# A change to a kernel

A Trainium2 kernel in raw Bass. Each change is traced through the code before it is run; then its result is given, and at the end why.

## The inputs

From the reference program:

~~~python
D_MODEL = 1024
BATCH = 1
SEQ = 4096
DEPTH = 1
HEAD_DIM = 64
SB_WIDTH = D_MODEL // 2
SB_HEADS = SB_WIDTH // HEAD_DIM
LRU_WIDTH = D_MODEL // 4
LRU_BLOCKS = LRU_WIDTH // HEAD_DIM
XA_WIDTH = D_MODEL // 4
XA_HEADS = XA_WIDTH // HEAD_DIM
D_MIX = SB_WIDTH + LRU_WIDTH + XA_WIDTH
N_MEM = 256
CONV_WIDTH = 4
LRU_C = 8.0
Q_BLOCK = 128
EPS = 1e-6
IN_SPLITS = (SB_WIDTH, SB_WIDTH, SB_WIDTH, SB_WIDTH, LRU_WIDTH, LRU_WIDTH, XA_WIDTH, XA_WIDTH)
D_IN = 4 * SB_WIDTH + 2 * LRU_WIDTH + 2 * XA_WIDTH
kernel_name = 'hymba_style_stickbreak_rglru_memxattn'
_drawn_inputs = setup_inputs
def setup_inputs(seed: int = 0) -> dict:
    key = jax.random.key(seed)
    ks = jax.random.split(key, 20)
    f32 = jnp.float32
    def gain(k, shape):
        return 1.0 + 0.02 * jax.random.normal(k, shape, f32)
    u = jax.random.uniform(ks[12], (DEPTH, LRU_WIDTH), f32, minval=0.9, maxval=0.999)
    a0 = u ** (1.0 / LRU_C)
    return {
        'x': jax.random.normal(ks[0], (BATCH, SEQ, D_MODEL), f32),
        'mem': jax.random.normal(ks[1], (BATCH, N_MEM, D_MODEL), f32),
        'norm_g': gain(ks[2], (DEPTH, D_MODEL)),
        'w_in': jax.random.normal(ks[3], (DEPTH, D_MODEL, D_IN), f32) * D_MODEL ** -0.5,
        'sb_q_g': gain(ks[4], (DEPTH, HEAD_DIM)),
        'sb_k_g': gain(ks[5], (DEPTH, HEAD_DIM)),
        'conv_w': jax.random.normal(ks[6], (DEPTH, CONV_WIDTH, LRU_WIDTH), f32) * CONV_WIDTH ** -0.5,
        'conv_b': 0.01 * jax.random.normal(ks[7], (DEPTH, LRU_WIDTH), f32),
        'w_rg': jax.random.normal(ks[8], (DEPTH, LRU_BLOCKS, HEAD_DIM, HEAD_DIM), f32) * HEAD_DIM ** -0.5,
        'b_rg': 0.01 * jax.random.normal(ks[9], (DEPTH, LRU_WIDTH), f32),
        'w_ig': jax.random.normal(ks[10], (DEPTH, LRU_BLOCKS, HEAD_DIM, HEAD_DIM), f32) * HEAD_DIM ** -0.5,
        'b_ig': 0.01 * jax.random.normal(ks[11], (DEPTH, LRU_WIDTH), f32),
        'lru_lambda': jnp.log(a0) - jnp.log1p(-a0),
        'xa_q_g': gain(ks[13], (DEPTH, HEAD_DIM)),
        'xa_k_g': gain(ks[14], (DEPTH, HEAD_DIM)),
        'mem_g': gain(ks[15], (DEPTH, D_MODEL)),
        'w_mem_kv': jax.random.normal(ks[16], (DEPTH, D_MODEL, 2 * XA_WIDTH), f32) * D_MODEL ** -0.5,
        'w_out': jax.random.normal(ks[17], (DEPTH, D_MIX, D_MODEL), f32) * D_MIX ** -0.5,
    }
def setup_inputs(seed=0):
    import zlib
    import numpy as np
    out = dict(_drawn_inputs(seed))
    spreads = {}
    factors = {'norm_g': 5.681,
     'sb_q_g': 8.0,
     'sb_k_g': 8.0,
     'conv_b': 12.635,
     'b_rg': 64.0,
     'b_ig': 64.0,
     'xa_q_g': 8.0,
     'xa_k_g': 8.0,
     'mem_g': 8.0}
    for name, (base, spread) in spreads.items():
        noise = np.random.default_rng([zlib.crc32(name.encode()), seed]).standard_normal(out[name].shape)
        drawn = base * np.exp(spread * noise) if base else spread * noise
        out[name] = __import__('jax').numpy.asarray(drawn.astype(out[name].dtype))
    for name, factor in factors.items():
        out[name] = (out[name] * factor).astype(out[name].dtype)
    return out
~~~

## The kernel

This version passes the check below. Parts that the changes do not touch are left out, as marked.

~~~python
from contextlib import ExitStack
import numpy as np
import concourse.bass as bass
from concourse import mybir
F32 = mybir.dt.float32
F16 = mybir.dt.float16
BF16 = mybir.dt.bfloat16
I32 = mybir.dt.int32
U32 = mybir.dt.uint32
ALU = mybir.AluOpType
ACT = mybir.ActivationFunctionType
AX = mybir.AxisListType
RMAX = bass.bass_isa.ReduceOp.max
P = 128
EPS = 1e-6
TOP = 2.0 ** 14
# ... lines 17 to 20 left out
LRU_C = 8.0
def hybrid_layer(nc, x, mem, norm_g, w_in, sb_q_g, sb_k_g, conv_w, conv_b, w_rg, b_rg, w_ig, b_ig,
                 lru_lambda, xa_q_g, xa_k_g, mem_g, w_mem_kv, w_out, out):
    S, D = x.shape[1], x.shape[2]
    NT = S // P
    KD = D // P
    GC = 512
    HD = sb_q_g.shape[1]
    HS = D // 2 // HD
    HX = D // 4 // HD
    NM = mem.shape[1]
    MT = NM // P
    LW = conv_w.shape[2]
    LH = LW // P
    TAPS = conv_w.shape[1]
    ZSCALE = HD ** -0.5
    HW = 2 * P
    SEG = HW + 1
    HB = HS // 2
    G_Q, G_K, G_V, G_SG, G_LRU, G_XA = range(6)
    ORDER = [G_Q, G_K, G_XA, G_LRU, G_SG, G_V]
    OC = D // GC
    x_t = x[0].rearrange("(t p) d -> t p d", p=P)
# ... lines 44 to 46 left out
    w_kv_v = w_mem_kv[0].rearrange("(k p) n -> p k n", p=P)
    mem_v = mem[0].rearrange("(m p) d -> p m d", p=P)
# ... lines 49 to 54 left out
    with ctx:
        def sb(name, shape, dt=F32):
            return ctx.enter_context(nc.sbuf_tensor(name, shape, dt))
        def sem(name):
            return ctx.enter_context(nc.semaphore(name))
        w_pair = sb("w_pair", [P, 6, 2, KD, GC], F16)
        wo_pair = sb("wo_pair", [P, OC, 2, KD, GC], F16)
        fail_g = sb("fail_and_take", [P, HS * SEG + HS * HW])
# ... lines 63 to 65 left out
        xy = sb("xy", [P, D])
# ... lines 67 to 69 left out
        y_hi = sb("y_hi", [P, KD, P], F16)
        y_lo = sb("y_lo", [P, KD, P], F16)
        q_raw = sb("q_raw", [P, HS, HD])
        k_raw = sb("k_raw", [P, HS, HD])
        xq_raw = sb("xq_raw", [P, HX, HD])
# ... lines 75 to 82 left out
        squares = turned[:, 0, :, :].rearrange("p c t -> p (c t)").bitcast(F32)
        mk_t = sb("mk_t", [P, HX // 2, NM])
        mv_sb = sb("mv_sb", [P, MT, HX * HD])
# ... lines 86 to 91 left out
        beta = rec_g
        h_sb = sb("h_sb", [P, LH, P])
        ident = sb("ident", [P, P])
# ... lines 95 to 101 left out
        gxk = sb("gxk", [P, 1])
# ... lines 103 to 106 left out
        lam = sb("lam", [P, LH])
        rate = sb("rate", [P, LH])
        tiny = sb("tiny", [P, 6, LH])
        mhalf_c = sb("mhalf_c", [P, 1])
# ... lines 111 to 115 left out
        g_scaled = sb("g_scaled", [P, 2, KD])
# ... lines 117 to 122 stand in the diff
        left = sb("left", [P, HS])
# ... lines 124 to 134 left out
        stage = [wo_pair[:, 0].rearrange("p a k n -> p (a k n)").bitcast(F32),
                 wo_pair[:, 1].rearrange("p a k n -> p (a k n)").bitcast(F32),
                 fail_g[:, 0:KD * GC]]
        stage = [s.rearrange("p (k n) -> p k n", n=GC) for s in stage]
        kv_raw = w_pair[:, G_V].rearrange("p a k n -> p (a k n)").bitcast(F32).rearrange("p (k n) -> p k n", n=GC)
        mem_area = w_pair[:, G_SG].rearrange("p a k n -> p (a k n)").bitcast(F32)
# ... lines 141 to 146 stand in the diff
        TURN = bank[4:6]
        SMALL = bank[6]
# ... lines 149 to 160 left out
        x_loaded = sem("x_loaded")
        res_loaded = sem("res_loaded")
# ... lines 163 to 168 stand in the diff
        zeroed = sem("zeroed")
        ident_zero = sem("ident_zero")
        const_made = sem("const_made")
# ... lines 172 to 174 left out
        w_hi = sem("w_hi")
        w_lo = sem("w_lo")
        w_step = sem("w_step")
        lam_abs = sem("lam_abs")
        lam_exp = sem("lam_exp")
        lam_step = sem("lam_step")
        lam_done = sem("lam_done")
        fail_ones = sem("fail_ones")
        m_sq = sem("m_sq")
        m_mid = sem("m_mid")
        m_rs = sem("m_rs")
        m_scaled = sem("m_scaled")
        m_turned = sem("m_turned")
        m_evac = sem("m_evac")
        m_kv = sem("m_kv")
        m_kv_sq = sem("m_kv_sq")
        m_kv_sum = sem("m_kv_sum")
        m_kv_norm = sem("m_kv_norm")
        m_k_turned = sem("m_k_turned")
        m_done = sem("m_done")
        passed = sem("passed")
        alone = ("Pool", "SP")
        def have(eng, signal, tile, each=1, short=0, ahead_of_loop=False):
            if not isinstance(tile, int) or tile >= 0:
                eng.wait_ge(signal, each * (tile + 1) - short)
                if ahead_of_loop or (not isinstance(tile, int) and eng.engine.name in alone):
                    eng.sem_inc(passed, 1)
# ... lines 202 to 233 left out
        CH = 6 + OC
        consts = [0]
# ... lines 236 to 252 stand in the diff
                sp.dma_start(dst[tile], src).then_inc(kept[name], 16)
            def body(n, p):
                X, A, B, C = stages(n)
                q = 1 - p
                if C:
                    sp.dma_start(x_res[:, :], x_t[n - 2]).then_inc(res_loaded, 16)
# ... lines 259 to 265 left out
                if X and not (isinstance(n, int) and n < 0):
# ... lines 267 to 282 stand in the diff
                                 (carry[:, 0, :], carry_kept[i]), (x_res[:, :], out_t[i])):
                    sp.dma_start(dst, src).then_inc(far_loaded, 16)
                with sp.Fori(0, n_steps) as j:
                    key = nc.s_assert_within(i - 2 - j, 0, NT - 3)
                    sp.dma_start(k_t[:, 0, :, :], k_kept[key]).then_inc(far_kv, 16)
                    sp.dma_start(v_sb[:, 0, :, :], v_kept[key]).then_inc(far_kv, 16)
                    have(sp, far["summed"], before + j)
                have(sp, far_row["result"], w)
                sp.dma_start(out_t[i], x_res[:, :]).then_inc(far_stored, 16)
# ... lines 292 to 294 left out
        def _(pool):
            pool.memset(ident[:, :], 0.0).then_inc(ident_zero, 1)
            pool.memset(rg_blocks[:, :, :], 0.0)
            pool.memset(ig_blocks[:, :, :], 0.0).then_inc(zeroed, 1)
# ... lines 299 to 303 left out
            pool.memset(conv_in[:, :, :], 0.0).then_inc(zeroed, 1)
            pool.wait_ge(zeroed, 2)
# ... lines 306 to 332 stand in the diff
                        hs = slice(half * HB, half * HB + HB)
# ... lines 334 to 338 left out
                if A:
                    have(pool, s["xq_sum"], n)
                    have(pool, s["normed"], n - 1)
                    pool.tensor_scalar(rs[:, :], ss[:, :], 1.0 / HD, EPS, ALU.mult, ALU.add).then_inc(s["rs_mid"], 1)
# ... lines 343 to 348 stand in the diff
                    pool.tensor_tensor(in_g[:, :, :], in_g[:, :, :], xc[:, :, :], ALU.mult).then_inc(s["ui_done"], 1)
                    have(pool, s["beta_done"], n - 1)
                    have(pool, s["ui_done"], n - 1)
                    pool.tensor_tensor(in_g[:, :, :], in_g[:, :, :], beta[:, :, :], ALU.mult).then_inc(s["u_done"], 1)
                if X:
                    have(pool, s["x_sq"], n + 1)
                    have(pool, s["x_scaled"], n)
                    pool.tensor_scalar(rs_x[:, :], ss_x[:, :], 1.0 / D / XTOP ** 2, EPS / XTOP ** 2, ALU.mult, ALU.add
# ... lines 357 to 362 stand in the diff
        @block.scalar
        def _(act):
            loads = [(g_in[:, :], norm_g[0].rearrange("(k p) -> p k", p=P)),
# ... lines 366 to 369 left out
            for h in range(LH):
                loads.append((cw[:, h, :], conv_w[0, :, h * P:(h + 1) * P].rearrange("j p -> p j")))
# ... lines 372 to 377 stand in the diff
            for dst, src in ((rg_blocks, w_rg), (ig_blocks, w_ig)):
                for b in range(LW // HD):
                    r = (b % 2) * HD
# ... lines 381 to 416 stand in the diff
                                          ACT.Copy, scale=WTOP)
                last.then_inc(signal, 1)
# ... lines 419 to 424 stand in the diff
                    act.activation(k_t[:, q, :, :], TURN[1][:, :].rearrange("p (c t) -> p c t", t=P), ACT.Copy,
# ... lines 426 to 438 stand in the diff
                        hs = slice(half * HB + odd, half * HB + HB, 2)
# ... lines 440 to 443 left out
                if B:
                    if isinstance(n, int) and n == 1:
                        act.wait_ge(fail_ones, 1)
                    sigmoids(0)
                if A:
                    have(act, proj_done[1], n)
                    have(act, s["q_sum"], n)
                    act.activation(k_raw[:, :, :], PROJ[1][:, :].rearrange("p (h d) -> p h d", d=HD), ACT.Copy,
# ... lines 452 to 457 stand in the diff
                    have(act, proj_done[2], n)
# ... lines 459 to 461 left out
                    act.activation(xq_raw[:, :, :], PROJ[0][:, 0:HX * HD].rearrange("p (h d) -> p h d", d=HD), ACT.Copy,
                                   scale=u)
# ... lines 464 to 469 stand in the diff
                    for g, (dst, bias) in enumerate(((rec_g, brg), (in_g, big))):
                        for h in range(LH):
                            at = (g * LH + h) * P
# ... lines 473 to 480 left out
                if B:
# ... lines 482 to 491 left out
                    for h in range(HX):
# ... lines 493 to 500 stand in the diff
                    act.activation(squares.bitcast(BF16), xy[:, :], ACT.Square, accum_out=ss_x[:, :]
                                   ).then_inc(s["x_sq"], 1)
                if A:
                    have(act, proj_done[3], n)
                    u = unscale[:, G_LRU:G_LRU + 1]
# ... lines 506 to 511 stand in the diff
                    if X:
                        have(act, s["x_sq"], n + 1)
# ... lines 514 to 524 stand in the diff
                    have(act, proj_done[5], n)
                    have(act, s["heads1"], n - 1)
                    have_dma(act, kept["v"], n - 1)
                    act.activation(v_sb[:, p, 0, :], PROJ[1][:, :], ACT.Copy, scale=VDOWN).then_inc(s["v_hi"], 1)
# ... lines 529 to 532 left out
                if X:
                    have(act, s["turned_x"], n + 1)
                    for b in range(2):
# ... lines 536 to 541 stand in the diff
                    u = before + j
# ... lines 543 to 553 left out
                               ).then_inc(far_row["hi"], 1)
# ... lines 555 to 585 stand in the diff
                ins.then_inc(w_step, 1)
                dve.wait_ge(w_step, w_count[0])
            def chunk_top(c):
# ... lines 589 to 594 stand in the diff
                    dve.wait_ge(w_top_all, c)
                dve.tensor_reduce(w_max[:, :], row_max[:, :], AX.X, ALU.max, apply_absolute_value=True).then_inc(w_top, 1)
            def chunk_factor(c):
                dve.wait_ge(w_top_all, c + 1)
                w_next(dve.tensor_scalar(w_exp[:, :], w_max_all[:, :], 1e-30, None, ALU.max))
                w_next(dve.tensor_scalar(w_exp[:, :].bitcast(U32), w_exp[:, :].bitcast(U32), EXPONENT, None, ALU.bitwise_and))
                w_next(dve.reciprocal(w_inv[:, :], w_exp[:, :]))
                at = ORDER[c] if c < 6 else c
                undo = 1.0 / TOP / (XTOP if c < 6 else 1.0)
                if at == G_V:
                    undo /= VDOWN * WTOP
                dve.tensor_scalar(unscale[:, at:at + 1], w_exp[:, :], undo, None, ALU.mult)
                if c >= 2:
                    dve.wait_ge(w_hi, c - 1)
                if c < 6:
                    ins = dve.tensor_scalar(g_scaled[:, c % 2, :], g_in[:, :], w_inv[:, :], TOP, ALU.mult, ALU.mult)
                else:
                    ins = dve.tensor_scalar(g_scaled[:, c % 2, 0:1], w_inv[:, :], TOP, None, ALU.mult)
                ins.then_inc(w_factor, 1)
            def chunk_low(c):
                dve.wait_ge(w_hi, c + 1)
                dve.wait_ge(w_factor, c + 1)
                if c < 6:
                    g = ORDER[c]
                    for k in range(KD):
                        last = dve.scalar_tensor_tensor(w_pair[:, g, 1, k, :], stage[c % 3][:, k, :],
                                                        g_scaled[:, c % 2, k:k + 1], w_pair[:, g, 0, k, :],
                                                        ALU.mult, ALU.subtract)
                    last.then_inc(w_lo, 1)
                else:
                    flat = "p k n -> p (k n)"
                    dve.scalar_tensor_tensor(wo_pair[:, c - 6, 1].rearrange(flat), stage[2].rearrange(flat),
                                             g_scaled[:, c % 2, 0:1], wo_pair[:, c - 6, 0].rearrange(flat),
                                             ALU.mult, ALU.subtract).then_inc(w_lo, 1)
            def memory_turned(m):
                dve.wait_ge(m_turned, m + 1)
                for b in range(2):
                    last = dve.tensor_copy(mem_t[:, 4 * b:4 * b + 4, m * P:(m + 1) * P],
                                           TURN[b][:, :].rearrange("p (k t) -> p k t", t=P))
                last.then_inc(m_evac, 1)
            def memory_keys():
# ... lines 636 to 675 stand in the diff
                                                    TURN[b][:, :].rearrange("p (c t) -> p c t", t=P), WTOP,
                                                    turned[:, 0, 4 * b:4 * b + 4, :], ALU.mult, ALU.subtract)
                last.then_inc(signal, 1)
# ... lines 679 to 684 stand in the diff
                    dve.tensor_scalar(q_t[:, :, :], TURN[0][:, :].rearrange("p (c t) -> p c t", t=P), gq[:, :], None,
# ... lines 686 to 721 left out
                def silu(signal, done, src, cols, group):
                    have(dve, signal, n)
                    dve.scalar_tensor_tensor(gate[:, p, cols], src, unscale[:, group:group + 1], gate[:, p, cols],
# ... lines 725 to 734 stand in the diff
                        dve.memset(left[:, :], 0.0).then_inc(s["left_done"], 1)
# ... lines 736 to 756 left out
                if A:
                    have(dve, s["rs_done"], n)
                    for raw, at, heads in ((q_raw, 0, HS), (k_raw, HS, HS), (xq_raw, 2 * HS, HX)):
# ... lines 760 to 765 stand in the diff
                    have(dve, s["beta_steps"], n - 1, 3, 2)
                    dve.reciprocal(beta[:, :, :], beta[:, :, :]).then_inc(s["beta_steps"], 1)
                    have(dve, s["beta_steps"], n - 1, 3, 1)
# ... lines 769 to 774 stand in the diff
# ... lines 775 to 819 left out
                if X:
                    have(dve, s["x_hi_done"], n + 1)
                    for b in range(2):
# ... lines 823 to 828 stand in the diff
# ... lines 829 to 836 left out
                    dve.reciprocal(y_inv[:, :], y_exp[:, :]).then_inc(s["y_steps"], 1)
                    have(dve, s["y_steps"], n - 1, 4)
                    dve.tensor_scalar(xy[:, :], xy[:, :], y_inv[:, :], TOP, ALU.mult, ALU.mult).then_inc(s["y_scaled"], 1)
                if C:
# ... lines 841 to 846 stand in the diff
            dve.wait_ge(left_top_all, 1)
            dve.tensor_scalar(go_on[:, :], left_all[:, :], 0.0, None, ALU.is_gt).then_inc(go_on_set, 1)
            def row(i, w, before, n_steps):
                have(dve, far_loaded, w, 64)
                dve.memset(xy[:, 0:GC], 0.0).then_inc(far_row["zero"], 1)
# ... lines 852 to 893 left out
# ... lines 894 to 919 stand in the diff
                    pe.matmul(dst, hi[:, k, :], pair[:, 0, k, :], start=k == 0, stop=False)
# ... lines 921 to 923 left out
            def body(n, p):
# ... lines 925 to 927 left out
                def project(c, free):
                    if not A:
# ... lines 930 to 937 stand in the diff
                def turn(src, dst):
# ... lines 939 to 972 left out
# ... lines 973 to 982 stand in the diff
                                         mk_t[r, h // 2, :], start=True, stop=True)
# ... lines 984 to 990 left out
                if C:
# ... lines 992 to 998 left out
                    for k in range(KD):
# ... lines 1000 to 1005 stand in the diff
# ... lines 1006 to 1119 left out
~~~

## The check

Each version is built for the chip and then run in the instruction-level simulator with its race detector on. The run must end, and the outputs must be finite and agree with the reference within bounds. A version can fail by a data race, a semaphore race, a deadlock, NaN or inf, wrong values, a read of memory that it has not written, or a refusal by the build. The simulator fills memory that was never written with NaN and refuses most reads of bytes that still belong to an earlier tile. The race detector takes semaphore waits and drains, with what follows from them, as order. Queue order serves between TensorE's matmuls and transposes, except in the row-tile case below; on another engine it does not order a compute instruction's write after an earlier compute instruction's read, whatever the distance. It also counts as data races, when nothing orders them, two engines on one PSUM bank and 32-partition quadrant, reads included; two matmuls from different row tiles of one tiling mode into one bank and quadrant; and two Pool instructions in which different Q7 cores both read or both write the same 16 partitions, the cores being counted from each operand's start partition. A wait on an engine's compute instruction covers its earlier compute instructions. Most reads of SBUF or PSUM bytes last written under another tensor's name are refused, padding included.

## Change 1, to the kernel above

~~~diff
--- before.py
+++ after.py
@@ -117,6 +117,8 @@
         unscale = sb("unscale", [P, 8])
         ss = sb("ss", [P, 20])
         rs = sb("rs", [P, 20])
+        ss_m = sb("ss_m", [P, MT * HX])
+        rs_m = sb("rs_m", [P, MT * HX])
         ss_x = sb("ss_x", [P, 1])
         rs_x = sb("rs_x", [P, 1])
         carry = sb("carry", [P, 2, HS])
@@ -141,6 +143,8 @@
         mem_raw = mem_area[:, 0:MT * D].rearrange("p (m d) -> p m d", d=D)
         mem_t = mem_area[:, MT * D:2 * MT * D].rearrange("p (k m) -> p k m", m=NM)
         mem_gain = x_res[:, :]
+        mk_raw = y_hi[:, :, :].rearrange("p k t -> p (k t)").bitcast(F32)
+        mk_squares = y_lo[:, :, :].rearrange("p k t -> p (k t)").bitcast(F32)
         bank = [ctx.enter_context(nc.psum_tensor(f"bank{i}", [P, GC], F32)) for i in range(8)]
         PROJ = bank[0:2]
         SCORE = bank[2:4]
@@ -163,6 +167,7 @@
         stored = sem("stored")
         kept = {k: sem(k + "_kept") for k in ("q", "k", "v", "gate", "carry")}
         const_loaded = sem("const_loaded")
+        gain_loaded = sem("gain_loaded")
         mem_loaded = sem("mem_loaded")
         kv_loaded = sem("kv_loaded")
         stage_loaded = [sem(f"stage_loaded{i}") for i in range(3)]
@@ -236,17 +241,19 @@
         block = ctx.enter_context(nc.Block())
         @block.sync
         def _(sp):
-            sp.dma_start(xy[:, :], x_t[0]).then_inc(x_loaded, 16)
-            sp.dma_start(mem_raw, mem_v).then_inc(mem_loaded, 16)
-            sp.dma_start(mem_gain, mem_g[0:1, :].to_broadcast([P, D])).then_inc(mem_loaded, 16)
-            for c in range(CH):
+            def load_chunk(c):
                 if c >= 3:
                     sp.wait_ge(w_lo, c - 2 if c < 6 else c)
                 src = w_in_g[ORDER[c]] if c < 6 else w_out_g[c - 6]
                 st = c % 3 if c < 6 else 2
                 sp.dma_start(stage[st], src).then_inc(stage_loaded[st], 16)
-                if c == 0:
-                    sp.dma_start(kv_raw, w_kv_v).then_inc(kv_loaded, 16)
+            load_chunk(0)
+            sp.dma_start(xy[:, :], x_t[0]).then_inc(x_loaded, 16)
+            load_chunk(1)
+            load_chunk(2)
+            sp.dma_start(mem_raw, mem_v).then_inc(mem_loaded, 16)
+            sp.dma_start(mem_gain, mem_g[0:1, :].to_broadcast([P, D])).then_inc(mem_loaded, 16)
+            sp.dma_start(kv_raw, w_kv_v).then_inc(kv_loaded, 16)
             def keep(name, dst, src, tile, ready):
                 for signal in ready:
                     have(sp, signal, tile)
@@ -267,16 +274,20 @@
                     have(sp, s["turned_y"], n - 2)
                     have(sp, s["turned_x"], n)
                     sp.dma_start(xy[:, :], x_t[n + 1]).then_inc(x_loaded, 16)
+                if isinstance(n, int) and n == 0:
+                    for c in range(3, 7):
+                        load_chunk(c)
                 if A:
                     have_dma(sp, kept["gate"], n - 1)
                     have_dma(sp, kept["v"], n - 1)
                     keep("gate", gate_kept, gate[:, p, 0:GC], n, [s["gate_sb"]])
                     keep("v", v_kept, v_sb[:, p, :, :], n, [s["v_read"]])
+                if isinstance(n, int) and n == 0:
+                    load_chunk(7)
                 if C:
                     have(sp, s["out_ready"], n - 2)
                     sp.dma_start(out_t[n - 2], x_res[:, :]).then_inc(stored, 16)
                     have_dma(sp, stored, n - 2)
-            sp.wait_ge(m_scaled, MT)
             steps(sp, body)
             def row(i, w, before, n_steps):
                 for dst, src in ((q_t[:, :, :], q_kept[i]), (gate[:, 0, 0:GC], gate_kept[i]),
@@ -306,27 +317,34 @@
             pool.memset(restart[:, :].rearrange("p (h s) -> p h s", s=SEG)[:, :, HW:SEG], 1.0)
             pool.affine_select(out=ident[:, :], in_=ident[:, :], compare_op=ALU.not_equal, fill=1.0, base=0,
                                pattern=[[-1, P]], channel_multiplier=1).then_inc(const_made, 1)
-            pool.wait_ge(m_sq, MT)
-            pool.tensor_scalar(rs[:, 0:MT], ss[:, 0:MT], 1.0 / D, EPS, ALU.mult, ALU.add).then_inc(m_mid, 1)
-            pool.wait_ge(m_mid, 1)
-            pool.tensor_tensor(rs[:, 0:MT], rs[:, 0:MT], mhalf_c[:, :].to_broadcast([P, MT]), ALU.pow).then_inc(m_rs, 1)
             def chunk_max(c):
                 pool.wait_ge(w_top, c + 1)
                 if c:
                     pool.wait_ge(w_factor, c)
                 pool.partition_all_reduce(w_max_all[:, :], w_max[:, :], P, RMAX).then_inc(w_top_all, 1)
-            for c in range(CH):
-                chunk_max(c)
-                if c == 1:
+            def memory_rows():
+                pool.wait_ge(m_sq, MT)
+                pool.tensor_scalar(rs_m[:, 0:MT], ss_m[:, 0:MT], 1.0 / D, EPS, ALU.mult, ALU.add).then_inc(m_mid, 1)
+                pool.wait_ge(m_mid, 1)
+                pool.tensor_tensor(rs_m[:, 0:MT], rs_m[:, 0:MT], mhalf_c[:, :].to_broadcast([P, MT]), ALU.pow
+                                   ).then_inc(m_rs, 1)
+            def memory_heads():
+                if True:
                     pool.wait_ge(m_kv_sum, MT)
-                    pool.tensor_scalar(rs[:, 0:MT * HX], ss[:, 0:MT * HX], 1.0 / HD, EPS, ALU.mult, ALU.add).then_inc(m_mid, 1)
+                    pool.tensor_scalar(rs_m[:, :], ss_m[:, :], 1.0 / HD, EPS, ALU.mult, ALU.add).then_inc(m_mid, 1)
                     pool.wait_ge(m_mid, 2)
-                    pool.tensor_tensor(rs[:, 0:MT * HX], rs[:, 0:MT * HX], mhalf_c[:, :].to_broadcast([P, MT * HX]),
+                    pool.tensor_tensor(rs_m[:, :], rs_m[:, :], mhalf_c[:, :].to_broadcast([P, MT * HX]),
                                        ALU.pow).then_inc(m_rs, 1)
-            pool.wait_ge(w_lo, CH)
-            pool.memset(fail_g[:, 0:HS * SEG], 1.0).then_inc(fail_ones, 1)
             def body(n, p):
                 X, A, B, C = stages(n)
+                first = isinstance(n, int) and n == 0
+                if first:
+                    chunk_max(1)
+                    memory_rows()
+                    chunk_max(2)
+                    chunk_max(3)
+                    memory_heads()
+                    chunk_max(4)
                 if B:
                     for half in range(2):
                         have(pool, s[f"sig{half}"], n - 1)
@@ -343,6 +361,8 @@
                     have(pool, s["rs_mid"], n)
                     pool.tensor_tensor(rs[:, :], rs[:, :], mhalf_c[:, :].to_broadcast([P, 20]), ALU.pow
                                        ).then_inc(s["rs_done"], 1)
+                if first:
+                    chunk_max(5)
                 if B:
                     have(pool, s["gates_read"], n - 1)
                     have(pool, s["conv"], n - 1, TAPS)
@@ -357,6 +377,12 @@
                                        ).then_inc(s["x_rs_mid"], 1)
                     have(pool, s["x_rs_mid"], n + 1)
                     pool.tensor_tensor(rs_x[:, :], rs_x[:, :], mhalf_c[:, :], ALU.pow).then_inc(s["x_rs"], 1)
+                if first:
+                    chunk_max(6)
+                    chunk_max(7)
+                    pool.wait_ge(w_lo, CH)
+                    pool.memset(fail_g[:, 0:HS * SEG], 1.0).then_inc(fail_ones, 1)
+            chunk_max(0)
             steps(pool, body)
             pool.wait_ge(left_top, 1)
             pool.partition_all_reduce(left_all[:, :], left_max[:, :], P, RMAX).then_inc(left_top_all, 1)
@@ -372,6 +398,8 @@
             for dst, src in ((gq, sb_q_g), (gk, sb_k_g), (gxq, xa_q_g), (gxk, xa_k_g)):
                 for i in range(2):
                     loads.append((dst[i * HD:(i + 1) * HD, :], src[0].rearrange("(d o) -> d o", o=1)))
+            dst, src = loads.pop(0)
+            act.dma_start(dst, src, allow_slow_non_contiguous=True).then_inc(gain_loaded, 16)
             for dst, src in loads:
                 act.dma_start(dst, src, allow_slow_non_contiguous=True).then_inc(const_loaded, 16)
             act.wait_ge(zeroed, 1)
@@ -381,36 +409,32 @@
                     act.dma_start(dst[r:r + HD, b // 2, r:r + HD], src[0, b]).then_inc(const_loaded, 16)
             n_const = 16 * (len(loads) + 2 * (LW // HD))
             consts[0] = n_const
-            act.wait_ge(mem_loaded, 32)
-            for m in range(MT):
-                act.activation(mem_t[:, 0:D // NM, :].rearrange("p k m -> p (k m)"), mem_raw[:, m, :], ACT.Square,
-                               accum_out=ss[:, m:m + 1]).then_inc(m_sq, 1)
-                act.wait_ge(m_sq, m + 1)
-            act.wait_ge(lam_abs, 1)
-            act.activation(tiny[:, 1, :], tiny[:, 0, :], ACT.Exp, scale=-1.0).then_inc(lam_exp, 1)
+            def memory_rows():
+                act.wait_ge(mem_loaded, 32)
+                for m in range(MT):
+                    act.activation(mem_t[:, 0:D // NM, :].rearrange("p k m -> p (k m)"), mem_raw[:, m, :], ACT.Square,
+                                   accum_out=ss_m[:, m:m + 1]).then_inc(m_sq, 1)
+                    act.wait_ge(m_sq, m + 1)
+                act.wait_ge(lam_abs, 1)
+                act.activation(tiny[:, 1, :], tiny[:, 0, :], ACT.Exp, scale=-1.0).then_inc(lam_exp, 1)
             def memory_values(m):
+                at = slice(m * HX * HD, (m + 1) * HX * HD)
                 act.wait_ge(m_kv, m + 1)
-                act.activation(mv_sb[:, m, :], PROJ[m][:, HX * HD:2 * HX * HD], ACT.Copy)
-                act.activation(xq_raw[:, :, :] if m == 0 else q_raw[:, 0:HX, :],
-                               PROJ[m][:, 0:HX * HD].rearrange("p (h d) -> p h d", d=HD), ACT.Copy)
-                act.activation(squares[:, m * HX * HD:(m + 1) * HX * HD], PROJ[m][:, 0:HX * HD], ACT.Square
-                               ).then_inc(m_kv_sq, 1)
-            for c in range(CH):
+                act.activation(mv_sb[:, m, :], SCORE[m][:, HX * HD:2 * HX * HD], ACT.Copy)
+                act.activation(mk_raw[:, at], SCORE[m][:, 0:HX * HD], ACT.Copy)
+                act.activation(mk_squares[:, at], SCORE[m][:, 0:HX * HD], ACT.Square).then_inc(m_kv_sq, 1)
+            def chunk_high(c):
                 act.wait_ge(w_factor, c + 1)
                 if c < 6:
                     g = ORDER[c]
-                    if g == G_SG:
+                    if g in (G_SG, G_V):
                         act.wait_ge(m_kv, MT)
                     for k in range(KD):
                         last = act.activation(w_pair[:, g, 0, k, :], stage[c % 3][:, k, :], ACT.Copy,
                                               scale=g_scaled[:, c % 2, k:k + 1])
-                    last.then_inc(w_hi, 1)
                 else:
-                    act.activation(wo_pair[:, c - 6, 0], stage[2], ACT.Copy,
-                                   scale=g_scaled[:, c % 2, 0:1]).then_inc(w_hi, 1)
-                if c == 0:
-                    for m in range(MT):
-                        memory_values(m)
+                    last = act.activation(wo_pair[:, c - 6, 0], stage[2], ACT.Copy, scale=g_scaled[:, c % 2, 0:1])
+                last.then_inc(w_hi, 1)
             def turned_high(signal):
                 for b in range(2):
                     last = act.activation(turned[:, 0, 4 * b:4 * b + 4, :], TURN[b][:, :].rearrange("p (c t) -> p c t", t=P),
@@ -419,6 +443,11 @@
             def body(n, p):
                 X, A, B, C = stages(n)
                 q = 1 - p
+                first = isinstance(n, int) and n == 0
+                if first:
+                    chunk_high(0)
+                    memory_rows()
+                    chunk_high(1)
                 if B:
                     have(act, s["turned_qk"], n - 1)
                     have_dma(act, kept["k"], n - 2)
@@ -426,13 +455,13 @@
                                    scale=gk[:, :]).then_inc(s["k_evac"], 1)
                 if A:
                     have(act, proj_done[0], n)
-                    if isinstance(n, int) and n == 0:
-                        act.wait_ge(m_k_turned, MT)
                     have(act, s["x_sq"], n)
                     act.activation(q_raw[:, :, :], PROJ[0][:, :].rearrange("p (h d) -> p h d", d=HD), ACT.Copy,
                                    scale=unscale[:, G_Q:G_Q + 1])
                     act.activation(squares, PROJ[0][:, :], ACT.Square, scale=unscale[:, G_Q:G_Q + 1]
                                    ).then_inc(s["q_read"], 1)
+                if first:
+                    chunk_high(2)
                 def sigmoids(half):
                     have(act, s[f"scores{half}"], n - 1)
                     for odd in range(2):
@@ -452,6 +481,10 @@
                                    scale=unscale[:, G_K:G_K + 1])
                     act.activation(squares, PROJ[1][:, :], ACT.Square, scale=unscale[:, G_K:G_K + 1]
                                    ).then_inc(s["k_read"], 1)
+                if first:
+                    for m in range(MT):
+                        memory_values(m)
+                    chunk_high(3)
                 if B:
                     sigmoids(1)
                 if A:
@@ -464,6 +497,8 @@
                     act.activation(squares[:, 0:HX * HD], PROJ[0][:, 0:HX * HD], ACT.Square, scale=u)
                     act.activation(gate[:, p, D - HX * HD:D], PROJ[0][:, HX * HD:GC], ACT.Sigmoid, scale=u
                                    ).then_inc(s["xa_read"], 1)
+                if first:
+                    chunk_high(4)
                 if B:
                     have(act, s["gates_done"], n - 1)
                     have(act, s["h_done"], n - 2)
@@ -493,8 +528,6 @@
                         last = act.activation(probs[:, h, :], SCORE[h % 2][:, (h // 2) * NM:(h // 2 + 1) * NM], ACT.Exp,
                                               bias=neg_mx[:, h:h + 1], scale=ZSCALE, accum_out=den[:, h:h + 1])
                     last.then_inc(s["p_done"], 1)
-                    have(act, s["beta_steps"], n - 1, 3)
-                    act.activation(beta[:, :, :], beta[:, :, :], ACT.Sqrt).then_inc(s["beta_done"], 1)
                 if X:
                     have_dma(act, x_loaded, n + 1)
                     have(act, s["xq_sum"], n)
@@ -506,6 +539,8 @@
                     act.activation(lx_raw[:, :], PROJ[1][:, 0:LW], ACT.Copy, scale=u)
                     act.activation(gate[:, p, D // 2:D // 2 + LW], PROJ[1][:, LW:GC], ACT.Sigmoid, scale=u
                                    ).then_inc(s["lru_read"], 1)
+                if first:
+                    chunk_high(5)
                 def weights_high(turned_done, evac_done):
                     have(act, turned_done, n - 1)
                     have(act, s["xq_sum"], n if A else n - 1)
@@ -514,11 +549,15 @@
                     turned_high(evac_done)
                 if B:
                     weights_high(s["turned_w0"], s["w0_act"])
+                    have(act, s["beta_steps"], n - 1, 3)
+                    act.activation(beta[:, :, :], beta[:, :, :], ACT.Sqrt).then_inc(s["beta_done"], 1)
                 if A:
                     have(act, proj_done[4], n)
                     have_dma(act, kept["gate"], n - 1)
                     act.activation(gate[:, p, 0:GC], PROJ[0][:, :], ACT.Sigmoid, scale=unscale[:, G_SG:G_SG + 1]
                                    ).then_inc(s["sg_read"], 1)
+                if first:
+                    chunk_high(6)
                 if B:
                     weights_high(s["turned_w1"], s["w1_act"])
                 if A:
@@ -536,6 +575,8 @@
                         last = act.activation(x_hi[:, 4 * b:4 * b + 4, :], TURN[b][:, :].rearrange("p (k t) -> p k t", t=P),
                                               ACT.Copy)
                     last.then_inc(s["x_hi_done"], 1)
+                if first:
+                    chunk_high(7)
             steps(act, body)
             def row(i, w, before, n_steps):
                 with act.Fori(0, n_steps) as j:
@@ -555,31 +596,33 @@
             rest(act, row)
         @block.vector
         def _(dve):
-            dve.wait_ge(const_loaded, consts[0])
-            dve.scalar_tensor_tensor(tiny[:, 0, :], lam[:, :], -1.0, lam[:, :], ALU.mult, ALU.max).then_inc(lam_abs, 1)
-            dve.wait_ge(lam_exp, 1)
-            count = [0]
-            def lam_next(ins):
-                count[0] += 1
-                ins.then_inc(lam_step, 1)
-                dve.wait_ge(lam_step, count[0])
-            lam_next(dve.tensor_scalar(tiny[:, 2, :], tiny[:, 1, :], 2.0, None, ALU.add))
-            lam_next(dve.reciprocal(tiny[:, 3, :], tiny[:, 2, :]))
-            lam_next(dve.tensor_tensor(tiny[:, 2, :], tiny[:, 1, :], tiny[:, 3, :], ALU.mult))
-            lam_next(dve.tensor_tensor(tiny[:, 3, :], tiny[:, 2, :], tiny[:, 2, :], ALU.mult))
-            lam_next(dve.tensor_scalar(tiny[:, 4, :], tiny[:, 3, :], 1.0 / 19, 1.0 / 17, ALU.mult, ALU.add))
-            for odd in (15, 13, 11, 9, 7, 5, 3, 1):
-                lam_next(dve.tensor_tensor(tiny[:, 4, :], tiny[:, 4, :], tiny[:, 3, :], ALU.mult))
-                lam_next(dve.tensor_scalar(tiny[:, 4, :], tiny[:, 4, :], 1.0 / odd, None, ALU.add))
-            lam_next(dve.tensor_tensor(tiny[:, 4, :], tiny[:, 4, :], tiny[:, 2, :], ALU.mult))
-            lam_next(dve.tensor_scalar(tiny[:, 5, :], lam[:, :], -1.0, 0.0, ALU.mult, ALU.max))
-            lam_next(dve.scalar_tensor_tensor(rate[:, :], tiny[:, 4, :], 2.0, tiny[:, 5, :], ALU.mult, ALU.add))
-            dve.tensor_scalar(rate[:, :], rate[:, :], -LRU_C, None, ALU.mult).then_inc(lam_done, 1)
-            dve.wait_ge(m_rs, 1)
-            dve.wait_ge(mem_loaded, 32)
-            for m in range(MT):
-                dve.scalar_tensor_tensor(mem_raw[:, m, :], mem_raw[:, m, :], rs[:, m:m + 1], mem_gain, ALU.mult, ALU.mult
-                                         ).then_inc(m_scaled, 1)
+            def lru_rate():
+                dve.wait_ge(const_loaded, consts[0])
+                dve.scalar_tensor_tensor(tiny[:, 0, :], lam[:, :], -1.0, lam[:, :], ALU.mult, ALU.max).then_inc(lam_abs, 1)
+                dve.wait_ge(lam_exp, 1)
+                count = [0]
+                def lam_next(ins):
+                    count[0] += 1
+                    ins.then_inc(lam_step, 1)
+                    dve.wait_ge(lam_step, count[0])
+                lam_next(dve.tensor_scalar(tiny[:, 2, :], tiny[:, 1, :], 2.0, None, ALU.add))
+                lam_next(dve.reciprocal(tiny[:, 3, :], tiny[:, 2, :]))
+                lam_next(dve.tensor_tensor(tiny[:, 2, :], tiny[:, 1, :], tiny[:, 3, :], ALU.mult))
+                lam_next(dve.tensor_tensor(tiny[:, 3, :], tiny[:, 2, :], tiny[:, 2, :], ALU.mult))
+                lam_next(dve.tensor_scalar(tiny[:, 4, :], tiny[:, 3, :], 1.0 / 19, 1.0 / 17, ALU.mult, ALU.add))
+                for odd in (15, 13, 11, 9, 7, 5, 3, 1):
+                    lam_next(dve.tensor_tensor(tiny[:, 4, :], tiny[:, 4, :], tiny[:, 3, :], ALU.mult))
+                    lam_next(dve.tensor_scalar(tiny[:, 4, :], tiny[:, 4, :], 1.0 / odd, None, ALU.add))
+                lam_next(dve.tensor_tensor(tiny[:, 4, :], tiny[:, 4, :], tiny[:, 2, :], ALU.mult))
+                lam_next(dve.tensor_scalar(tiny[:, 5, :], lam[:, :], -1.0, 0.0, ALU.mult, ALU.max))
+                lam_next(dve.scalar_tensor_tensor(rate[:, :], tiny[:, 4, :], 2.0, tiny[:, 5, :], ALU.mult, ALU.add))
+                dve.tensor_scalar(rate[:, :], rate[:, :], -LRU_C, None, ALU.mult).then_inc(lam_done, 1)
+            def memory_scale():
+                dve.wait_ge(m_rs, 1)
+                dve.wait_ge(mem_loaded, 32)
+                for m in range(MT):
+                    dve.scalar_tensor_tensor(mem_raw[:, m, :], mem_raw[:, m, :], rs_m[:, m:m + 1], mem_gain,
+                                             ALU.mult, ALU.mult).then_inc(m_scaled, 1)
             w_count = [0]
             def w_next(ins):
                 w_count[0] += 1
@@ -589,6 +632,8 @@
                 st = c % 3 if c < 6 else 2
                 dve.wait_ge(stage_loaded[st], 16 * (c // 3 + 1 if c < 6 else c - 3))
                 w_next(dve.tensor_reduce(row_max[:, :], stage[st], AX.X, ALU.max, apply_absolute_value=True))
+                if c == 0:
+                    dve.wait_ge(gain_loaded, 16)
                 if c < 6:
                     w_next(dve.tensor_tensor(row_max[:, :], row_max[:, :], g_in[:, :], ALU.mult))
                 if c:
@@ -636,40 +681,20 @@
                 for m in range(MT):
                     dve.wait_ge(m_kv_sq, m + 1)
                     at = slice(m * HX * HD, (m + 1) * HX * HD)
-                    dve.tensor_reduce(ss[:, m * HX:(m + 1) * HX], squares[:, at].rearrange("p (h d) -> p h d", d=HD),
+                    dve.tensor_reduce(ss_m[:, m * HX:(m + 1) * HX], mk_squares[:, at].rearrange("p (h d) -> p h d", d=HD),
                                       AX.X, ALU.add).then_inc(m_kv_sum, 1)
             def memory_keys_norm():
                 dve.wait_ge(m_rs, 2)
+                heads = mk_raw.rearrange("p (h d) -> p h d", d=HD)
+                dve.tensor_tensor(heads, heads, rs_m[:, :].unsqueeze(2).to_broadcast([P, MT * HX, HD]), ALU.mult
+                                  ).then_inc(m_kv_norm, 1)
+            def memory_keys_turned():
+                dve.wait_ge(m_k_turned, 1)
                 for m in range(MT):
-                    raw = xq_raw[:, :, :] if m == 0 else q_raw[:, 0:HX, :]
-                    r = rs[:, m * HX:(m + 1) * HX].unsqueeze(2).to_broadcast([P, HX, HD])
-                    dve.tensor_tensor(raw, raw, r, ALU.mult).then_inc(m_kv_norm, 1)
-                for m in range(MT):
-                    dve.wait_ge(m_k_turned, MT)
-                    dve.tensor_scalar(mk_t[:, :, m * P:(m + 1) * P],
-                                      SMALL[:, m * 2 * P:(m + 1) * 2 * P].rearrange("p (c t) -> p c t", t=P),
-                                      gxk[:, :], None, ALU.mult).then_inc(m_done, 1)
-            for m in range(MT):
-                memory_turned(m)
-            chunk_top(0)
-            for c in range(CH):
-                if c + 1 < 6:
-                    if c == 1:
-                        pass
-                    chunk_factor(c)
-                    if c == 0:
-                        memory_keys()
-                    chunk_top(c + 1)
-                    chunk_low(c)
-                    if c == 1:
-                        memory_keys_norm()
-                else:
-                    chunk_factor(c)
-                    chunk_low(c)
-                    if c + 1 < CH:
-                        chunk_top(c + 1)
-            dve.wait_ge(const_made, 1)
-            dve.wait_ge(zeroed, 2)
+                    last = dve.tensor_scalar(mk_t[:, :, m * P:(m + 1) * P],
+                                             SMALL[:, m * 2 * P:(m + 1) * 2 * P].rearrange("p (c t) -> p c t", t=P),
+                                             gxk[:, :], None, ALU.mult)
+                last.then_inc(m_done, 1)
             def turned_low(signal):
                 for b in range(2):
                     last = dve.scalar_tensor_tensor(turned[:, 1, 4 * b:4 * b + 4, :],
@@ -679,6 +704,19 @@
             def body(n, p):
                 X, A, B, C = stages(n)
                 q = 1 - p
+                first = isinstance(n, int) and n == 0
+                def next_chunk(c):
+                    chunk_factor(c)
+                    if c + 1 < 6:
+                        chunk_top(c + 1)
+                    chunk_low(c)
+                    if 6 <= c + 1 < CH:
+                        chunk_top(c + 1)
+                if first:
+                    next_chunk(0)
+                    lru_rate()
+                    memory_scale()
+                    next_chunk(1)
                 if B:
                     have(dve, s["turned_qk"], n - 1)
                     have_dma(dve, kept["q"], n - 2)
@@ -725,10 +763,17 @@
                                              ALU.mult, ALU.mult).then_inc(done, 1)
                 if A:
                     head_sums(s["q_read"], s["q_sum"], 0, HS)
+                if first:
+                    next_chunk(2)
+                    for m in range(MT):
+                        memory_turned(m)
                 if B:
                     stick(0)
                 if A:
                     head_sums(s["k_read"], s["k_sum"], HS, HS)
+                if first:
+                    memory_keys()
+                    next_chunk(3)
                 if B:
                     stick(1)
                     if isinstance(n, int) and n == 1:
@@ -760,6 +805,9 @@
                         last = dve.tensor_tensor(raw[:, :, :], raw[:, :, :],
                                                  rs[:, at:at + heads].unsqueeze(2).to_broadcast([P, heads, HD]), ALU.mult)
                     last.then_inc(s["normed"], 1)
+                if first:
+                    memory_keys_norm()
+                    next_chunk(4)
                 if B:
                     have(dve, s["tanh_done"], n - 1)
                     dve.tensor_scalar(beta[:, :, :], tanh_l[:, :, :], -1.0, 1.0, ALU.mult, ALU.add).then_inc(s["beta_steps"], 1)
@@ -769,6 +817,9 @@
                     flat = "p h t -> p (h t)"
                     dve.scalar_tensor_tensor(beta[:, :, :].rearrange(flat), tanh_l[:, :, :].rearrange(flat), -2.0,
                                              beta[:, :, :].rearrange(flat), ALU.mult, ALU.mult).then_inc(s["beta_steps"], 1)
+                if first:
+                    memory_keys_turned()
+                    next_chunk(5)
                 if A:
                     silu(s["lru_read"], s["gate_l"], PROJ[1][:, LW:GC], slice(D // 2, D // 2 + LW), G_LRU)
                 if B:
@@ -823,6 +874,9 @@
                         last = dve.tensor_tensor(x_lo[:, 4 * b:4 * b + 4, :], TURN[b][:, :].rearrange("p (k t) -> p k t", t=P),
                                                  x_hi[:, 4 * b:4 * b + 4, :], ALU.subtract)
                     last.then_inc(s["x_lo_done"], 1)
+                if first:
+                    next_chunk(6)
+                    next_chunk(7)
                 if B:
                     have(dve, s["y_mixed"], n - 1)
                     dve.tensor_reduce(y_max[:, :], xy[:, :], AX.X, ALU.max, apply_absolute_value=True)\
@@ -841,6 +895,7 @@
                     have(dve, out_done[1], n - 2)
                     dve.scalar_tensor_tensor(x_res[:, GC:D], PROJ[1][:, :], y_un[:, p, 1:2], x_res[:, GC:D],
                                              ALU.mult, ALU.add).then_inc(s["out_ready"], 1)
+            chunk_top(0)
             steps(dve, body)
             dve.wait_ge(s["left_done"], NT)
             dve.tensor_reduce(left_max[:, :], left[:, :], AX.X, ALU.max).then_inc(left_top, 1)
@@ -894,26 +949,28 @@
         @block.tensor
         def _(pe):
             pe.wait_ge(const_made, 1)
-            for m in range(MT):
-                pe.wait_ge(m_scaled, m + 1)
-                if m:
-                    pe.wait_ge(m_evac, m)
-                for k in range(KD):
-                    last = pe.transpose(TURN[k // 4][:, (k % 4) * P:(k % 4 + 1) * P], mem_raw[:, m, k * P:(k + 1) * P], ident[:, :])
-                last.then_inc(m_turned, 1)
-            pe.wait_ge(kv_loaded, 16)
-            for m in range(MT):
-                pe.wait_ge(m_evac, m + 1)
-                for k in range(KD):
-                    last = pe.matmul(PROJ[m][:, :], mem_t[:, k, m * P:(m + 1) * P], kv_raw[:, k, :],
-                                     start=k == 0, stop=k == KD - 1)
-                last.then_inc(m_kv, 1)
-            for m in range(MT):
-                pe.wait_ge(m_kv_norm, m + 1)
-                raw = xq_raw if m == 0 else q_raw
-                for c in range(HX // 2):
-                    last = pe.transpose(SMALL[:, (2 * m + c) * P:(2 * m + c + 1) * P],
-                                        raw[:, 2 * c:2 * c + 2, :].rearrange("p h d -> p (h d)"), ident[:, :])
+            def memory_product():
+                for m in range(MT):
+                    pe.wait_ge(m_scaled, m + 1)
+                    if m:
+                        pe.wait_ge(m_evac, m)
+                    else:
+                        have(pe, s["x_lo_done"], 0)
+                    for k in range(KD):
+                        last = pe.transpose(TURN[k // 4][:, (k % 4) * P:(k % 4 + 1) * P], mem_raw[:, m, k * P:(k + 1) * P],
+                                            ident[:, :])
+                    last.then_inc(m_turned, 1)
+                pe.wait_ge(kv_loaded, 16)
+                for m in range(MT):
+                    pe.wait_ge(m_evac, m + 1)
+                    for k in range(KD):
+                        last = pe.matmul(SCORE[m][:, :], mem_t[:, k, m * P:(m + 1) * P], kv_raw[:, k, :],
+                                         start=k == 0, stop=k == KD - 1)
+                    last.then_inc(m_kv, 1)
+            def memory_keys_turn():
+                pe.wait_ge(m_kv_norm, 1)
+                for c in range(MT * HX // 2):
+                    last = pe.transpose(SMALL[:, c * P:(c + 1) * P], mk_raw[:, c * P:(c + 1) * P], ident[:, :])
                 last.then_inc(m_k_turned, 1)
             def pair_product(dst, hi, lo, pair, done):
                 for k in range(KD):
@@ -930,8 +987,6 @@
                         return
                     if static and n == 0:
                         pe.wait_ge(w_lo, c + 1)
-                        if c < 2:
-                            pe.wait_ge(m_done, MT)
                     for signal, tile in free:
                         have(pe, signal, tile)
                     pair_product(PROJ[c % 2][:, :], x_hi, x_lo, w_pair[:, ORDER[c]], proj_done[c])
@@ -973,10 +1028,14 @@
                 if B:
                     have(pe, s["sig0"], n - 1)
                     scores(1)
+                if static and n == 0:
+                    memory_product()
                 project(2, [(s["q_read"], n)])
                 if B:
                     have(pe, s["sig1"], n - 1)
                     have(pe, s["xqc_evac"], n - 1)
+                    if static and n == 1:
+                        pe.wait_ge(m_done, 1)
                     for h in range(HX):
                         r = slice((h % 2) * HD, (h % 2 + 1) * HD)
                         last = pe.matmul(SCORE[h % 2][:, (h // 2) * NM:(h // 2 + 1) * NM], xq_t[r, h // 2, :],
@@ -1000,6 +1059,8 @@
                         last = pe.transpose(TURN[k // 4][:, (k % 4) * P:(k % 4 + 1) * P], xy[:, k * P:(k + 1) * P], ident[:, :])
                     last.then_inc(s["turned_y"], 1)
                 project(3, [(s["k_read"], n)])
+                if static and n == 0:
+                    memory_keys_turn()
                 def turn_weights(src, signal):
                     for i in range(8):
                         last = pe.transpose(TURN[i // 4][:, (i % 4) * P:(i % 4 + 1) * P],
~~~

### Trace

1. Hunks in diff order.
 - 117, 141: new `ss_m`, `rs_m` (8 columns of fp32 each); `mk_raw` views `y_hi`, `mk_squares` views `y_lo`.
 - 163, 236, 267: `gain_loaded`; SP loads chunks 0-2 first, chunks 3-6 and 7 inside step 0; the SP wait on `m_scaled` is removed.
 - 306, 343, 357: Pool's `chunk_max`, memory statistics and the `fail_g` memset move into step 0.
 - 372-536: on ScalarE `g_in` has its own semaphore, memory values read `SCORE[m]`, and `chunk_high(0..7)` is spread over step 0; the beta Sqrt moves later.
 - 555-841: on VectorE `lru_rate`, `memory_scale`, `next_chunk(0..7)` and the key work move into step 0; waits on `const_made` and `zeroed` are removed.
 - 894-1000: on PE `memory_product`, `memory_keys_turn` and the `m_done` wait move.

2. Sizes of the views. D=1024, KD=8, HD=64, HX=4, MT=2. `y_hi` holds 8*128=1024 fp16, which is 512 fp32; keys need MT*HX*HD=512. The slices 0:256 and 256:512 fill it. `MT * HX // 2` = 4 transposes of 128 columns fill `SMALL` as 2m+c did before. Tensor names stay `y_hi` and `y_lo`, so the view reads the bytes under the name that wrote them.

3. `ss_m` and `rs_m`: can Pool's second write of `rs_m` meet VectorE's read in `memory_scale`? Pool waits `m_kv_sum` >= 2, which VectorE raises after `memory_scale`. VectorE's write of `ss_m` follows `m_kv_sq`, `m_kv`, `m_scaled`, `m_rs`, hence Pool's read. Closed both ways.

4. Removed SP wait: `x_res` holds `mem_gain` until `memory_scale` reads it. SP's `load_chunk(7)` in step 0 has `sp.wait_ge(w_lo, c)` with c=7, and the seventh `w_lo` follows `memory_scale` on VectorE. The x_res load at n=2 is therefore ordered. The removed `dve.wait_ge(zeroed, 2)` and `const_made` wait are replaced by `dve.wait_ge(w_top_all, c + 1)` at c=0, because `chunk_max(0)` stands after Pool's memsets.

5. Constants: `loads.pop(0)` removes `g_in` before `n_const` is formed, so the count matches the remaining DMAs. `chunk_top(0)` waits `gain_loaded` >= 16 before it reads `g_in`. Other constants sit behind `const_loaded` in `lru_rate`, and ScalarE follows through `lam_abs`.

6. Banks: `memory_product` writes `TURN` after `x_lo_done` >= 1, then waits `m_evac`. `SCORE` is read by ScalarE before `m_kv_sq`; PE waits `m_kv_norm` in step 0, which follows it, before any step 1 scores. `SMALL` is read by VectorE before `next_chunk(5)`, and `project(5)` waits `w_lo` >= 6. The hidden lines 939-972 may hold other SMALL writers; they are not judged.

7. Memory under w_pair: chunk 4 overwrites `mem_area` and chunk 5 overwrites `kv_raw`; both now sit behind `act.wait_ge(m_kv, MT)`, after PE's reads. Stage 2 is reloaded for c=5 at `w_lo` >= 3, for c=6 at >= 6, for c=7 at >= 7, each after the last reader.

8. Progress of step 0, run by hand. VectorE: `next_chunk(0)` needs `w_top_all`=1 (Pool before the steps) and `w_hi`=1 (`chunk_high(0)`, which needs `w_factor`=1). `lru_rate` needs `lam_exp`, given by ScalarE's `memory_rows`. `memory_scale` needs `m_rs`=1; Pool has `chunk_max(1)` then its `memory_rows`. `next_chunk(1)` needs `w_hi`=2, and ScalarE is at `chunk_high(1)`. No wait is stuck.

9. Chunks 2 and 3. PE `project(0)` and `project(1)` need `w_lo` 1 and 2. ScalarE gives `q_read`, then `chunk_high(2)` waits `w_factor` >= 3; VectorE, past `q_sum`, runs `chunk_factor(2)`. `memory_turned` alternates with PE's `memory_product`. ScalarE gives `k_read`, reads the values, and `chunk_high(3)` waits 4, which VectorE sets in `next_chunk(3)` after `memory_keys`. Chunk 3's load itself waits for `w_lo` >= 1.

10. Chunks 4 and 5. Pool does `memory_heads` and `chunk_max(4)`, then the row statistics; VectorE gives `normed`, `m_kv_norm`, and `chunk_factor(4)`, `w_factor`=5. ScalarE's `chunk_high(4)` stands after `xa_read`, so it meets it. PE turns the keys after `project(3)`, and `next_chunk(5)` sets `w_factor`=6. `chunk_high(5)`, after `lru_read`, gives `w_hi`=6. Then `chunk_low(5)` gives `w_lo`=6, SP loads chunk 6, and `chunk_top(6)` completes. Six factors have been issued.

11. Chunk 6: does ScalarE reach it in the same relative place as VectorE? ScalarE order after `sg_read` at n=0: `chunk_high(6)`, then `v_hi`, then under `if X` the copy ending in `last.then_inc(s["x_hi_done"], 1)`, then `chunk_high(7)`. `chunk_high(6)` opens with `act.wait_ge(w_factor, c + 1)`, that is >= 7.

12. The seventh `w_factor` comes only from `chunk_factor(6)`, called in `next_chunk(6)`. On VectorE that call stands after the block `have(dve, s["x_hi_done"], n + 1)` ... `then_inc(s["x_lo_done"], 1)`. With n=0 the wait is 1*(1+1)=2.

13. Can `x_hi_done` already be 2? Step n=-1 prepares tile 0 and gives 1. The second increment is ScalarE's block in step 0, behind `chunk_high(6)`. X is true at n=0, since SP loads `x_t[n + 1]` there and tile 1 of 32 must be prepared; the definition of `stages` is left out, but `isinstance(n, int) and n < 0` under X shows the -1 step. ScalarE waits for VectorE's factor, VectorE for ScalarE's `x_hi_done`. The cycle is closed.

14. Could another engine break it? Pool supplies `w_top_all`, SP stage data, PE `turned_x`. None raises `w_factor` or `x_hi_done`. Each engine runs its own stream and passes no wait out of order, so the cycle holds on every schedule. The `v_hi` increment also lies behind `chunk_high(6)`, which can stop VectorE even sooner in its left-out V part.

15. The remaining moves, `chunk_high(7)` and `load_chunk(7)`, are not reached through this point. The moved beta Sqrt is in step 1 and cannot matter first. No race or illegal operand was found in the printed part of step 0. The forecast is a deadlock in step 0: ScalarE at `w_factor` >= 7, VectorE at `x_hi_done` >= 2 or at an earlier wait on the V evacuation.

Verdict before the run: it deadlocks (chance of passing: 3 in 100).

### Result

The version deadlocked.

~~~text
DeadlockException: Deadlock detected!
simulate(): machine quiescent with 19 timeline(s) still parked — deadlock:
  core 0 I-1605: parked on SemWait { wait: SyncWait { sync_type: semaphore, id: 127, ant_name: Some("t_v_hi"), wait_mode: sem_ge_imm, wait_value: Some(1), wait_reg: None }, receive_overhead_ns: 7 }
  core 0 I-2683: parked on SemWait { wait: SyncWait { sync_type: semaphore, id: 169, ant_name: Some("t_x_hi_done"), wait_mode: sem_ge_imm, wait_value: Some(2), wait_reg: None }, receive_overhead_ns: 12 }
  core 0 I-486: parked on SemWait { wait: SyncWait { sync_type: semaphore, id: 201, ant_name: Some("w_top"), wait_mode: sem_ge_imm, wait_value: Some(8), wait_reg: None }, receive_overhead_ns: 8 }
  core 0 I-72: parked on SemWait { wait: SyncWait { sync_type: semaphore, id: 128, ant_name: Some("t_v_read"), wait_mode: sem_ge_imm, wait_value: Some(1), wait_reg: None }, receive_overhead_ns: 0 }
[cut]
~~~

## Trying a fix

Steps 11 to 14 found it. `t_x_hi_done` >= 2 and `t_v_hi` >= 1 lack increments queued behind `chunk_high(6)`; `w_top` >= 8 is Pool's `chunk_max(7)`. The message is cut. ScalarE must run `chunk_high(6)` after its `x_hi_done` block, matching VectorE's order.

~~~diff
--- before.py
+++ after.py
@@ -557,6 +557,4 @@
                     act.activation(gate[:, p, 0:GC], PROJ[0][:, :], ACT.Sigmoid, scale=unscale[:, G_SG:G_SG + 1]
                                    ).then_inc(s["sg_read"], 1)
-                if first:
-                    chunk_high(6)
                 if B:
                     weights_high(s["turned_w1"], s["w1_act"])
@@ -577,4 +575,5 @@
                     last.then_inc(s["x_hi_done"], 1)
                 if first:
+                    chunk_high(6)
                     chunk_high(7)
             steps(act, body)
~~~

ScalarE now gives `v_hi` and `x_hi_done` first, so VectorE can reach `next_chunk(6)`. `v_read` then frees SP for `load_chunk(7)` once `w_lo` is 7, `chunk_top(7)` gives `w_top` 8, and Pool finishes `chunk_max(7)`. The stage buffers keep their guards. The remaining risk is a second fault hidden until now: the moved beta Sqrt in step 1 may meet a left-out VectorE or PE wait, or a moved buffer may race. Chance of passing: 80 in 100.

The patched version passed the check.

The run confirms that moving `chunk_high(6)` behind `x_hi_done` cures the deadlock, with no second fault in the simulator; the patched version was not run on a chip. No wait is added or dropped. Calling `chunk_factor(6)` on VectorE before its V part would likely also break the cycle, but that part is left out and this was not run.

## Why change 1 failed

The deciding rule comes from the code: a wait cannot end when its only remaining increment lies, in another engine's stream, behind a wait for something that this engine gives later. Before the change ScalarE and VectorE ran their whole chunk loops ahead of `steps`, so no chunk wait of these two engines stood among their waits of a tile. The skill's page on hangs names an unsatisfiable set of semaphore waits as a cause, so a chip would be expected to hang too (not run).

The trace in hindsight. The forecast was right. Steps 11 to 13 decided it, and they hold. Step 13 inferred X at n=0 from other lines, since `stages` is left out; the reported wait for value 2 agrees, but it names neither its engine nor its step, so it does not settle it. Step 14's remark that V "can stop VectorE even sooner" rested on left-out lines; the parked `v_hi` and `v_read` waits support it. An engine parks at one wait at a time, so the `v_hi` and `x_hi_done` waits cannot both be VectorE's; the printed part of the message does not show which is, and ScalarE's wait for `w_factor` >= 7 is not among its lines. Step 6 left other `SMALL` writers open; the patched version keeps that code and passed, so the simulator saw no conflict there.

To carry over. When preparation work is interleaved into the per-tile streams of several engines, place each producer and consumer call against the other engine's surrounding waits: here `chunk_high(6)` stood ahead of `v_hi` and `x_hi_done`, while its supplier `chunk_factor(6)` stood behind the wait for `x_hi_done` and, it seems, behind a left-out wait for `v_hi`.
